# A change to a kernel

A Trainium2 kernel in Tile for eight cores. Each change is traced through the code before it is run; then its result is given, and at the end why.

## The inputs

From the reference program:

~~~python
D_MODEL = 1024
BATCH = 1
SEQ = 512
DEPTH = 2
N_A = DEPTH // 2
N_B = DEPTH - N_A
HG_HEADS = 8
HG_EXPAND = 128
HG_FDIM = HG_HEADS * HG_EXPAND
HG_HEAD_V = D_MODEL // HG_HEADS
HG_CHUNK = 64
DA_HEADS = 8
DA_HEAD_DIM = D_MODEL // (2 * DA_HEADS)
DA_V_DIM = 2 * DA_HEAD_DIM
DA_QDIM = DA_HEADS * 2 * DA_HEAD_DIM
DA_VDIM_TOTAL = DA_HEADS * DA_V_DIM
Q_BLOCK = 128
REL_BUCKETS = 32
REL_MAX_DIST = 128
D_FF = 2816
CONV_W = 3
EPS = 1e-6
kernel_name = 'yoco_hgrn2_diffattn_convffn'
_drawn_inputs = setup_float32
def setup_float32(seed: int = 0) -> dict:
    key = jax.random.key(0)
    ks = jax.random.split(key, 22)
    def nrm(k, shape, scale):
        return jax.random.normal(k, shape, jnp.float32) * scale
    def gain(k, shape):
        return 1.0 + nrm(k, shape, 0.02)
    D = D_MODEL
    return {
        'x': nrm(ks[0], (BATCH, SEQ, D), 1.0),
        'a_w_in': nrm(ks[1], (N_A, D, 3 * HG_FDIM + HG_HEADS * HG_HEAD_V), D ** -0.5),
        'a_w_out': nrm(ks[2], (N_A, HG_HEADS * HG_HEAD_V, D), (HG_HEADS * HG_HEAD_V) ** -0.5),
        'a_gnorm': gain(ks[3], (N_A, HG_HEADS * HG_HEAD_V)),
        'a_lb_logits': nrm(ks[4], (N_A + 1, HG_FDIM), 0.5),
        'b_w_q': nrm(ks[5], (N_B, D, DA_QDIM), D ** -0.5),
        'b_w_o': nrm(ks[6], (N_B, DA_VDIM_TOTAL, D), DA_VDIM_TOTAL ** -0.5),
        'b_lam_q1': nrm(ks[7], (N_B, DA_HEAD_DIM), 0.1),
        'b_lam_k1': nrm(ks[8], (N_B, DA_HEAD_DIM), 0.1),
        'b_lam_q2': nrm(ks[9], (N_B, DA_HEAD_DIM), 0.1),
        'b_lam_k2': nrm(ks[10], (N_B, DA_HEAD_DIM), 0.1),
        'b_subln': gain(ks[11], (N_B, DA_V_DIM)),
        'kv_norm': gain(ks[12], (D,)),
        'kv_w': nrm(ks[13], (D, DA_QDIM + DA_VDIM_TOTAL), D ** -0.5),
        'rel_table': nrm(ks[14], (REL_BUCKETS, DA_HEADS), 0.5),
        'norm_mix': gain(ks[15], (DEPTH, D)),
        'norm_ffn': gain(ks[16], (DEPTH, D)),
        'ffn_w_up': nrm(ks[17], (DEPTH, D, 2 * D_FF), D ** -0.5),
        'ffn_conv_w': nrm(ks[18], (DEPTH, CONV_W, 2 * D_FF), CONV_W ** -0.5),
        'ffn_conv_b': nrm(ks[19], (DEPTH, 2 * D_FF), 0.02),
        'ffn_w_down': nrm(ks[20], (DEPTH, D_FF, D), D_FF ** -0.5),
        'final_norm': gain(ks[21], (D,)),
    }
def setup_float32(seed=0):
    import zlib
    import numpy as np
    out = dict(_drawn_inputs(seed))
    spreads = {}
    factors = {'a_gnorm': 4.178,
     'b_lam_k1': 24.272,
     'b_lam_q2': 21.912,
     'b_lam_k2': 33.955,
     'b_subln': 24.53,
     'kv_norm': 4.083,
     'norm_ffn': 2.907,
     'final_norm': 7.537,
     'b_lam_q1': 8.0,
     'ffn_conv_b': 2.777}
    for name, (base, spread) in spreads.items():
        noise = np.random.default_rng([zlib.crc32(name.encode()), seed]).standard_normal(out[name].shape)
        drawn = base * np.exp(spread * noise) if base else spread * noise
        out[name] = __import__('jax').numpy.asarray(drawn.astype(out[name].dtype))
    for name, factor in factors.items():
        out[name] = (out[name] * factor).astype(out[name].dtype)
    return out
def setup_inputs():
    return {k: jnp.asarray(v).astype(jnp.bfloat16) for k, v in setup_float32(0).items()}
~~~

## The kernel

This version passes the check below. Parts that the changes do not touch are left out, as marked.

~~~python
import math
import numpy as np
import ml_dtypes
from concourse import mybir
import concourse.bass as bass
BF = mybir.dt.bfloat16
F32 = mybir.dt.float32
HF = mybir.dt.float16
U8 = mybir.dt.uint8
ALU = mybir.AluOpType
AF = mybir.ActivationFunctionType
AX = mybir.AxisListType
EPS = 1e-6
GROUPS = [list(range(8))]
LAMBDA_INIT = 0.8 - 0.6 * math.exp(-0.3 * 1)
# ... lines 16 to 29 left out
def _bucket(n):
# ... lines 31 to 33 left out
    v = np.log(np.float32(max(n, 1)) / np.float32(16)) / np.float32(math.log(128 / 16))
    return min(16 + int(np.float32(v) * np.float32(16)), 31)
def _consts():
    eye = np.eye(128, dtype=np.float32)
    anti = eye[::-1].copy()
# ... lines 39 to 52 left out
def kernel(tc, ins, outs):
    nc = tc.nc
    V, A, P, T, SP = nc.vector, nc.scalar, nc.gpsimd, nc.tensor, nc.sync
# ... lines 56 to 60 left out
    with (
        tc.sbuf_pool(name="w", bufs=1) as wp,
        tc.sbuf_pool(name="a", bufs=1) as ap_,
        tc.sbuf_pool(name="t", bufs=2) as tp,
        tc.tile_pool(name="dr", bufs=1, space=bass.MemoryType.DRAM) as dr,
        tc.tile_pool(name="psm", bufs=4, space=bass.MemoryType.PSUM) as psm,
        tc.tile_pool(name="pss", bufs=4, space=bass.MemoryType.PSUM) as pss,
    ):
        def mm():
            return psm.tile([128, 512], F32, name="mm", tag="mm")
        def sm():
            return pss.tile([128, 512], F32, name="sm", tag="sm")
        def smb():
            return pss.tile([128, 1024], BF, name="smb", tag="sm")
        xsb = wp.tile([128, 4, 1024], BF, name="xsb", tag="e0")
        xv = ins["x"][0].rearrange("(n p) d -> p n d", p=128)
        ident = wp.tile([128, 128], BF, name="ident")
# ... lines 78 to 87 left out
        ones = wp.tile([128, 128], BF, name="ones")
        onesf = wp.tile([128, 256], F32, name="onesf")
        negh = wp.tile([128, 4], F32, name="negh")
# ... lines 91 to 101 left out
        wdn = [wp.tile([128, 3, 1024], BF, name="wdn0"), None]
        def load_up(l):
            uv = ins["ffn_w_up"][l].rearrange("(k p) (g c) -> p g k c", p=128, g=2)
            for g in range(2):
                SP.dma_start(out=wup[l][:, g], in_=uv[:, g, :, ds(rk * 352, 352)])
        def load_dn(l):
            for j, m in enumerate(MS):
                SP.dma_start(out=wdn[l][0:m, j], in_=ins["ffn_w_down"][l][j * 128 : j * 128 + m, :])
        def load_in(s_):
            SP.dma_start(out=win[:, s_], in_=wiv[:, s_, :, ds(rk * 128, 128)])
        A.dma_start(out=stg[0:16, :], in_=ins["norm_mix"][:, :].rearrange("l (k p) -> (l k) p", p=128))
        A.dma_start(out=stg[16:24, :], in_=ins["kv_norm"][:].rearrange("(k p) -> k p", p=128))
        A.dma_start(out=stb[1:3, :], in_=ins["a_lb_logits"][:, :])
        A.dma_start(out=stb[0:1, :], in_=ins["a_gnorm"][:, :])
        P.dma_start(out=stc[0:12, :], in_=cw[:, ds(rkp * 352, 352)])
        P.dma_start(out=stc[12:16, :], in_=cb[:, ds(rkp * 352, 352)])
# ... lines 118 to 123 stand in the diff
        SP.dma_start(out=ident[:], in_=C["eye"][:, :])
        with tc.manual_schedule(engines={mybir.EngineType.SP}):
            for n in range(2):
                SP.dma_start(out=xsb[:, n, :], in_=xv[:, n, :])
            load_in(1)
            for n in range(2, 4):
                SP.dma_start(out=xsb[:, n, :], in_=xv[:, n, :])
            load_in(0)
            load_in(2)
            SP.dma_start(out=mask[:], in_=C["mask"][:, :])
            load_in(3)
            SP.dma_start(out=xc[:], in_=xv[:, :, ds(rk * 128, 128)])
            colw(wout, ins["a_w_out"][0])
            load_up(0)
            load_dn(0)
            SP.dma_start(out=onehot[:], in_=C["onehot"][:, :])
# ... lines 140 to 156 left out
        big = [[ap_.tile([128, 8, 256], HF, name=f"rx_{i}{h}") for h in H2] for i in range(5)]
# ... lines 158 to 160 left out
        s_o, s_x1, s_x2, s_x3 = [[ap_.tile([128, 8, 2], F32, name=f"sx_{i}{h}") for h in H2] for i in range(4)]
        shared = [t for lst in (*big, s_o, s_x1, s_x2, s_x3) for t in lst]
        with tc.collective(replica_groups=GROUPS, shared_outs=[t[:] for t in shared], sems=28) as cc:
# ... lines 164 to 170 left out
            def power(ss, n, dt=F32):
                r = tp.tile([128, n], dt, name=f"rs_r{n}", tag=f"rs_r{n}{dt}", bufs=4)
                P.tensor_tensor(r[:], ss, negh[:, 0:n], op=ALU.pow)
                return r
            def mean(ss, dim, n):
                t = tp.tile([128, n], F32, name=f"rs_t{n}", tag=f"rs_t{n}", bufs=3)
                V.tensor_scalar(t[:], ss, 1.0 / dim, EPS, op0=ALU.mult, op1=ALU.add)
                return t
            def bcast(r, n, name):
                ps = sm()
                for i in range(n):
                    T.matmul(ps[:, i * 128 : (i + 1) * 128], lhsT=r[:, i : i + 1].to_broadcast([128, 128]), rhs=ident[:], start=True, stop=True)
                rb = tp.tile([128, n * 128], F32, name=name, tag="rb", bufs=3)
                A.copy(rb[:], ps[:, 0 : n * 128])
                return rb
            def norm_a(recv, both=False):
                t = tp.tile([128, 2], F32, name="tot", tag="tot", bufs=3)
                V.reduce_sum(t[:], recv[:].rearrange("p r n -> p n r"), axis=AX.X)
                r = power(t[:], 2, HF)
                return r, t
            def send_ssq(dst, sq):
                ps = sm()
                for i in range(2):
                    T.matmul(ps[:, i : i + 1], lhsT=sq[:, i * 128 : (i + 1) * 128], rhs=ones[:, 0:1], start=True, stop=True)
                t = tp.tile([128, 2], F32, name="ssend", tag="ssend", bufs=4)
                V.tensor_scalar(t[:], ps[:, 0:2], 1.0 / 1024.0, EPS / 8.0, op0=ALU.mult, op1=ALU.add)
# ... lines 197 to 206 left out
            hT = wp.tile([128, 8, 512], HF, name="hT", tag="e1")
            ss0 = [tp.tile([128, 2], F32, name=f"ss0{h}", bufs=1) for h in H2]
            rst0, rb0 = [], []
            ld = tp.tile([128, 1], F32, name="ld", bufs=1)
            lt = tp.tile([128, 1], F32, name="lt", bufs=1)
# ... lines 212 to 214 left out
            for n in range(4):
                s_ = ap_.tile([128, 128], BF, name=f"scm{n}")
                P.memset(s_[:], 0.0)
                scm.append(s_)
            uu = {}
            for j in range(3):
                u = ap_.tile([128, 2, 514], HF, name=f"u{j}")
                P.memset(u[:, :, 0:2], 0.0)
                uu[0, j] = uu[1, j] = u
            qz = [[ap_.tile([128, 256], HF, name=f"qz{h}{c}") for c in range(2)] for h in H2]
            for h in H2:
                for c in range(2):
                    P.memset(qz[h][c][64 * (1 - c) : 64 * (1 - c) + 64, :], 0.0)
            diag = {}
            def make_diag(l, j, g):
                d = diag[l, j, g] = wp.tile([128, 3, 128], BF, name=f"diag{l}{j}{g}")
                for t in range(3):
                    P.tensor_scalar(d[:, t, :], ident[:], convw(l, j, t, g), None, op0=ALU.mult)
            def proj(seg, h):
                ps = mm()
                for k in range(8):
                    T.matmul(ps[:, 0:256], lhsT=win[:, seg, k, :], rhs=hT[:, k, h * 256 : (h + 1) * 256], start=(k == 0), stop=(k == 7))
                return ps
            pts = {}
            def x_t(n):
                pts[n] = smb()
                ptv = pts[n][:].rearrange("p (k t) -> p k t", k=8)
                for k in range(8):
                    T.transpose(ptv[:, k, :], xsb[:, n, k * 128 : (k + 1) * 128], ident[:])
            def x_e(n):
                ptv = pts[n][:].rearrange("p (k t) -> p k t", k=8)
                o_ = hT[:, :, n * 128 : (n + 1) * 128]
                V.tensor_tensor(o_[:, 0:5], ptv[:, 0:5], g0[:, 0:5].unsqueeze(2).to_broadcast([128, 5, 128]), op=ALU.mult)
                for k in range(5, 8):
                    A.activation(o_[:, k], ptv[:, k], AF.Copy, scale=g0[:, k : k + 1])
            def x_s(n):
                sc = ss0[n // 2][:, n % 2 : n % 2 + 1]
                jk = tp.tile([128, 1024], BF, name="junk", tag="junk")
                if n % 2:
                    V.scalar_tensor_tensor(jk[:], xsb[:, n], 1.0, xsb[:, n], op0=ALU.mult, op1=ALU.mult, accum_out=sc)
                else:
                    A.activation(jk[:], xsb[:, n], AF.Square, accum_out=sc)
            r0h = []
            def x_norm(h):
                t = mean(ss0[h][:], 1024.0, 2)
                r16 = power(t[:], 2, HF)
                rst0.append(power(t[:], 2))
                r0h.append(r16)
            th, kk, qs, eq, ek, vv, zq, zg, sgl = [], [], [], [], [], [], [], [], []
            bcum = ap_.tile([128, 512], F32, name="bcum")
            bv_ = bcum[:].rearrange("p (c t) -> p c t", t=64)
            gd = tp.tile([128, 8], F32, name="gd", bufs=1)
            G = wp.tile([128, 8], F32, name="G")
            dmid = []
            def gate_f(h):
                ps = proj(1, h)
                rb0.append(bcast(r0h[h], 2, f"rb0{h}"))
                z = tp.tile([128, 256], F32, name="zf", tag="z", bufs=4)
                V.tensor_tensor(z[:], ps[:, 0:256], rb0[h][:], op=ALU.mult)
                t = ap_.tile([128, 256], F32, name=f"th{h}")
                A.activation(t[:], z[:], AF.Tanh, scale=0.5)
                th.append(t)
            def gate_k(h):
                k_ = ap_.tile([128, 256], HF, name=f"kk{h}")
                V.tensor_scalar(k_[:], th[h][:], lan[:], la[:, 0:1], op0=ALU.mult, op1=ALU.add)
                kk.append(k_)
# ... lines 281 to 283 left out
            def in_ze(seg, h, lst):
                ps = zps[seg, h]
                z = ap_.tile([128, 256], F32, name=f"z{seg}{h}", tag=f"z{seg}{h}")
                V.tensor_tensor(z[:], ps[:, 0:256], rb0[h][:], op=ALU.mult)
                lst.append(z)
            def in_v(h):
                ps = mm()
                for n in range(2):
                    for k in range(8):
                        t0 = h * 256 + n * 128
                        T.matmul(ps[:, n * 128 : (n + 1) * 128], lhsT=hT[:, k, t0 : t0 + 128], rhs=win[:, 2, k, :], start=(k == 0), stop=(k == 7))
                vps_[h] = ps
            vps_ = {}
            def out_v(h):
                ps = vps_[h]
                for n in range(2):
                    v_ = ap_.tile([128, 128], HF, name=f"vv{h}{n}")
                    A.activation(v_[:], ps[:, n * 128 : (n + 1) * 128], AF.Copy, scale=rst0[h][:, n : n + 1])
                    vv.append(v_)
            lfs = []
            def decay_ln(h):
                lf = tp.tile([128, 256], F32, name="lf", tag="lf")
                A.activation(lf[:], th[h][:], AF.Ln, scale=la[:, 0:1], bias=la[:, 1:2])
                lfs.append(lf)
            def decay_scan(h):
                V.tensor_tensor_scan(
                    bcum[:, h * 256 : (h + 1) * 256], onesf[:], lfs[h][:],
                    0.0 if h == 0 else bcum[:, 255:256], op0=ALU.mult, op1=ALU.add,
                )
            def decay_mid(h):
                d = tp.tile([128, 256], F32, name="dd", tag="dd")
                cs = slice(4 * h, 4 * h + 4)
                V.tensor_tensor(d[:].rearrange("p (c t) -> p c t", t=64), bv_[:, cs, :], bv_[:, cs, 31:32].to_broadcast([128, 4, 64]), op=ALU.subtract)
                V.tensor_scalar(d[:], d[:], 85.0, -85.0, op0=ALU.min, op1=ALU.max)
                dmid.append(d)
                a0, a1 = (0, 3) if h == 0 else (3, 7)
                V.tensor_tensor(gd[:, a0:a1], bv_[:, a0 + 1 : a1 + 1, 31], bv_[:, a0:a1, 31], op=ALU.subtract)
            def decay_exp(h):
                d = dmid[h]
                a0, a1 = (0, 3) if h == 0 else (3, 7)
                e2 = ap_.tile([128, 256], BF, name=f"ek{h}")
                A.activation(e2[:], d[:], AF.Exp, scale=-1.0)
                A.activation(G[:, a0:a1], gd[:, a0:a1], AF.Exp)
                e1 = ap_.tile([128, 256], BF, name=f"eq{h}")
                A.activation(e1[:], d[:], AF.Exp)
                eq.append(e1)
                ek.append(e2)
            def silu_q(h):
                q_ = ap_.tile([128, 256], HF, name=f"qs{h}")
                A.activation(q_[:], zq[h][:], AF.Silu)
                qs.append(q_)
            def silu_g(h):
                sg = ap_.tile([128, 256], HF, name=f"sgl{h}")
                A.activation(sg[:], zg[h][:], AF.Silu)
                sgl.append(sg)
            x0 = wp.tile([128, 512], F32, name="x0")
            xg0 = wp.tile([128, 512], F32, name="xg0")
            def own_x():
                pt = smb()
                for n in range(4):
                    T.transpose(pt[:, n * 128 : (n + 1) * 128], xc[:, n, :], ident[:])
                A.copy(x0[:], pt[:, 0:512])
                A.activation(xg0[:], pt[:, 0:512], AF.Copy, scale=gf[0])
            state = [None, None]
            qe, ke, hops, sbs, kts = {}, {}, {}, {}, {}
            def recur_k(h):
                ke[h] = tp.tile([128, 256], BF, name="ke", tag="ke")
                V.tensor_tensor(ke[h][:], kk[h][:], ek[h][:], op=ALU.mult)
            def recur_t(h):
                for n in range(2):
                    pk = smb()
                    T.transpose(pk[:, 0:128], ke[h][:, n * 128 : (n + 1) * 128], ident[:])
                    kt = kts[2 * h + n] = tp.tile([128, 128], BF, name="kt", tag="kt")
                    V.tensor_copy(kt[:], pk[:, 0:128])
            def recur_s(gnn):
                for c in range(2):
# ... lines 360 to 362 left out
                    pkv = sm()
                    T.matmul(pkv[:, 0:128], lhsT=kts[gnn][c * 64 : c * 64 + 64, :], rhs=vv[gnn][c * 64 : c * 64 + 64, :], start=True, stop=True)
                    U = tp.tile([128, 128], F32, name="U", tag="U", bufs=3)
                    if gc == 0:
                        V.tensor_copy(U[:], pkv[:, 0:128])
                    else:
                        V.scalar_tensor_tensor(U[:], state[0][:], G[:, gc - 1 : gc], pkv[:, 0:128], op0=ALU.mult, op1=ALU.add)
                    state[0] = U
                    Sb = sbs[gc] = tp.tile([128, 128], BF, name="Sb", tag="Sb", bufs=7)
                    V.tensor_scalar_mul(Sb[:], U[:], G[:, gc : gc + 1])
            def recur_q(h):
                qe[h] = tp.tile([128, 256], BF, name="qe", tag="qe")
                V.tensor_tensor(qe[h][:], qs[h][:], eq[h][:], op=ALU.mult)
                hops[h] = mm()
                for n in range(2):
                    sl = slice(n * 128, (n + 1) * 128)
                    ps = sm()
                    T.matmul(ps[:, 0:128], lhsT=ke[h][:, sl], rhs=qe[h][:, sl], start=True, stop=True)
                    V.copy_predicated(scm[2 * h + n][:], mask[:], ps[:, 0:128])
            def recur_o(h):
                ops = hops[h]
                for n in range(2):
                    gnn = 2 * h + n
                    sl = slice(n * 128, (n + 1) * 128)
                    T.matmul(ops[:, sl], lhsT=vv[gnn][:], rhs=scm[gnn][:], start=True, stop=False)
                    for c in range(2):
                        gc = 2 * gnn + c
                        if gc > 0:
                            cs = slice(n * 128 + c * 64, n * 128 + c * 64 + 64)
                            T.matmul(ops[:, cs], lhsT=sbs[gc - 1][:], rhs=qe[h][:, cs], start=False, stop=(c == 1))
            def recur_out(h):
                og = ap_.tile([128, 256], HF, name=f"og{h}", tag=f"og{h}")
                V.scalar_tensor_tensor(og[:], hops[h][:, 0:256], gn, sgl[h][:], op0=ALU.mult, op1=ALU.mult)
                gather(r_o[h], og[:])
                sq = tp.tile([128, 256], BF, name="sq", tag="sq")
                A.activation(sq[:], hops[h][:, 0:256], AF.Square)
                return lambda: send_ssq(s_o[h], sq)
            vecb = wp.tile([128, 24], F32, name="vecb")
            def foldw(w, c0):
                for k in range(0, 8, 2):
                    P.tensor_tensor(w[:, k : k + 2, :].bitcast(HF), w[:, k : k + 2, :], vecb[:, c0 + k : c0 + k + 2].unsqueeze(2).to_broadcast([128, 2, 128]), op=ALU.mult)
            x1 = [ap_.tile([128, 256], F32, name=f"x1{h}") for h in H2]
# ... lines 405 to 407 left out
            def mix(h, mid=None):
                ps = mm()
                for k in range(8):
                    T.matmul(ps[:, 0:256], lhsT=wout[:, k, :], rhs=r_o[h][:, k, :], start=(k == 0), stop=(k == 7))
# ... lines 412 to 415 left out
                V.tensor_tensor(t1[:], ps[:, 0:256], rb[:], op=ALU.mult)
                xs = xs1[h] = ap_.tile([128, 256], HF, name=f"xs1{h}")
                V.scalar_tensor_tensor(xs[:], t1[:], gf[0], xg0[:, h * 256 : (h + 1) * 256], op0=ALU.mult, op1=ALU.add)
                gather(r_x1[h], xs[:])
                return t1
            def mix_x(h, t1):
                V.tensor_tensor(x1[h][:], t1[:], x0[:, h * 256 : (h + 1) * 256], op=ALU.add)
                sq = tp.tile([128, 256], BF, name="sq", tag="sq")
                A.activation(sq[:], x1[h][:], AF.Square)
                return lambda: send_ssq(s_x1[h], sq)
# ... lines 426 to 429 left out
            def up(l, h, j, g):
# ... lines 431 to 435 left out
                for k in range(8):
                    T.matmul(psv[0:m, g, :], lhsT=wup[l][:, g, k, j * 128 : j * 128 + m], rhs=rx[:, k, :], start=(k == 0), stop=(k == 7))
                if g == 1 and j == 0:
                    rbf[l, h] = bcast(rbf[l, h], 2, f"rbf{l}{h}")
                if g == 1:
                    u, rb = uu[l, j], rbf[l, h]
                    V.tensor_tensor(u[0:m, :, 2 + h * 256 : 258 + h * 256], psv[0:m], rb[0:m].unsqueeze(1).to_broadcast([m, 2, 256]), op=ALU.mult)
            def conv(l, h, j, pe=False):
                m, u = MS[j], uu[l, j]
                t0 = h * 256
                hj = ap_.tile([128, 256], HF, name=f"hh{l}{h}{j}", tag=f"hh{h}{j}")
                hhs[l, h, j] = hj
                sg = tp.tile([128, 256], HF, name="sgf", tag="sgf", bufs=3)
                cp = sm()
                cpv = cp[:].rearrange("p (g t) -> p g t", g=2)
                for g in range(2 if pe else 1):
                    for t in range(3):
                        T.matmul(cpv[0:m, g, :], lhsT=diag[l, j, g][0:m, t, 0:m], rhs=u[0:m, g, t0 + t : t0 + t + 256], start=(t == 0), stop=(t == 2))
                if pe:
                    A.activation(sg[0:m], cpv[0:m, 0, :], AF.Silu, bias=convb(l, j, 0)[0:m])
                    V.scalar_tensor_tensor(hj[0:m], cpv[0:m, 1, :], convb(l, j, 1)[0:m], sg[0:m], op0=ALU.add, op1=ALU.mult)
                    return
                c = tp.tile([128, 256], F32, name="cv", tag="cv", bufs=3)
                cl = tp.tile([128, 256], HF, name="cl", tag="cl", bufs=3)
                A.activation(c[0:m], u[0:m, 1, t0 : t0 + 256], AF.Identity, scale=convw(l, j, 0, 1)[0:m], bias=convb(l, j, 1)[0:m])
                for t in (1, 2):
                    o_ = cl if t == 2 else c
                    V.scalar_tensor_tensor(o_[0:m], u[0:m, 1, t0 + t : t0 + t + 256], convw(l, j, t, 1)[0:m], c[0:m], op0=ALU.mult, op1=ALU.add)
                A.activation(sg[0:m], cpv[0:m, 0, :], AF.Silu, bias=convb(l, j, 0)[0:m])
                V.tensor_tensor(hj[0:m], cl[0:m], sg[0:m], op=ALU.mult)
            x2 = [ap_.tile([128, 256], F32, name=f"x2{h}") for h in H2]
            ysa = wp.tile([128, 2, 8, 256], HF, name="ysa", tag="e0")
            pd0 = {}
            def down0_a(h, mid=None):
                pd0[h] = [mm() for _ in range(4)]
                for s2 in range(4):
                    if mid and s2 == 2:
                        mid()
                    psv = pd0[h][s2][:].rearrange("p (g t) -> p g t", g=2)
                    for si in range(2):
                        for j in (0, 1):
                            c0 = (2 * s2 + si) * 128
                            T.matmul(psv[:, si, :], lhsT=wdn[0][0 : MS[j], j, c0 : c0 + 128], rhs=hhs[0, h, j][0 : MS[j]], start=(j == 0 and si == 0), stop=False)
            def down0_b(h):
                ys = ysa[:, h]
                m = MS[2]
                for s2 in range(4):
                    psv = pd0[h][s2][:].rearrange("p (g t) -> p g t", g=2)
                    for si in range(2):
                        c0 = (2 * s2 + si) * 128
                        T.matmul(psv[:, si, :], lhsT=wdn[0][0:m, 2, c0 : c0 + 128], rhs=hhs[0, h, 2][0:m], start=False, stop=(si == 1))
                    if s2 % 2:
                        V.tensor_copy(ys[:, 2 * s2 : 2 * s2 + 2, :], psv)
                    else:
                        A.copy(ys[:, 2 * s2 : 2 * s2 + 2, :], psv)
# ... lines 491 to 493 left out
            nlam = wp.tile([128, 1], F32, name="nlam")
            sgain = wp.tile([128, 1], F32, name="sgain")
            def attn_params():
                for c0, w_ in ((0, 512), (512, 128)):
                    ps = sm()
                    T.matmul(ps[0:1, 0:w_], lhsT=tab[:], rhs=onehot[:, c0 : c0 + w_], start=True, stop=True)
                    V.tensor_copy(brow[:, c0 : c0 + w_], ps[0:1, 0:w_])
                bdr = dr.tile([1, 640], BF, name="bdr")
                SP.dma_start(out=bdr[:], in_=brow[:])
                base = bdr[:]
                SP.dma_start(out=bt[:], in_=bass.AP(tensor=base.tensor, offset=base.offset, ap=[[1, 128], [1, 512]]))
            ls = tp.tile([128, 2], F32, name="ls", bufs=1)
            le = tp.tile([128, 2], F32, name="le", bufs=1)
            def attn_lam_a():
                lp = tp.tile([128, 2, 64], F32, name="lp", bufs=1)
                lv4 = lamv[:].rearrange("p (a b) c -> p a b c", b=2)
                V.tensor_tensor(lp[:], lv4[:, :, 0, :], lv4[:, :, 1, :], op=ALU.mult)
                V.reduce_sum(ls[:], lp[:], axis=AX.X)
                V.tensor_scalar(sgain[:], subln, 1.0 - LAMBDA_INIT, 0.0, op0=ALU.mult, op1=ALU.add)
            def attn_lam_b():
                A.activation(le[:], ls[:], AF.Exp)
            def attn_lam_c():
                V.tensor_tensor(nlam[:], le[:, 1:2], le[:, 0:1], op=ALU.subtract)
                V.tensor_scalar(nlam[:], nlam[:], LAMBDA_INIT, 0.0, op0=ALU.subtract, op1=ALU.add)
            def sum0(h):
                ps = sm()
                for k in range(8):
                    T.matmul(ps[:, 0:256], lhsT=ident[:], rhs=r_y0[h][:, k, :], start=(k == 0), stop=(k == 7))
                xs = ap_.tile([128, 256], HF, name=f"xs2{h}")
                V.tensor_tensor(xs[:], ps[:, 0:256], x1[h][:], op=ALU.add)
                gather(r_x2[h], xs[:])
                V.tensor_tensor(x2[h][:], ps[:, 0:256], x1[h][:], op=ALU.add)
                sq = tp.tile([128, 256], BF, name="sq", tag="sq")
                A.activation(sq[:], x2[h][:], AF.Square)
                return lambda: send_ssq(s_x2[h], sq)
# ... lines 529 to 535 stand in the diff
            akq = {}
            def attn_kq(h):
                rx = r_x2[h]
                wk_, wq_ = [w[:].bitcast(HF) for w in (wk, wq)]
                ps = akq[h] = sm()
                for k in range(8):
                    T.matmul(ps[:, 0:256], lhsT=wk_[:, k, :], rhs=rx[:, k, :], start=(k == 0), stop=(k == 7))
                for k in range(8):
                    T.matmul(ps[:, 256:512], lhsT=wq_[:, k, :], rhs=rx[:, k, :], start=(k == 0), stop=(k == 7))
            rav = {}
            def attn_kqe(h):
                ps = akq[h]
                r16, t_ = ra[h]
                rb = bcast(r16, 2, f"rba{h}")
                rav[h] = power(t_[:], 2)
                for c in range(2):
                    pr = slice(64 * c, 64 * c + 64)
                    V.tensor_tensor(qz[h][c][pr, :], ps[pr, 256:512], rb[pr, :], op=ALU.mult)
                V.tensor_tensor(kT[:, h * 256 : (h + 1) * 256], ps[:, 0:256], rb[:], op=ALU.mult)
            avp = {}
            def attn_pv(h):
                rx = r_x2[h]
                ps = avp[h] = sm()
                for n in range(2):
                    for k in range(8):
# ... lines 561 to 570 stand in the diff
                W = (i + 1) * 128
                sps = [mm(), mm()]
                mx = tp.tile([128, 2], F32, name="mx", tag="mx")
                l_ = tp.tile([128, 2], F32, name="l_", tag="l_")
                pe = []
                for c in range(2):
# ... lines 577 to 583 stand in the diff
            def attn_t(h, n):
# ... lines 585 to 631 stand in the diff
                A.activation(g2[:], x2[h][:], AF.Copy, scale=gf[1])
                xg2[h] = g2
            def attn_proj(h):
                ps = mm()
                for k in range(8):
                    T.matmul(ps[:, 0:256], lhsT=wo[:, k, :], rhs=r_o2[h][:, k, :], start=(k == 0), stop=(k == 7))
                xs = ap_.tile([128, 256], HF, name=f"xs3{h}")
                V.scalar_tensor_tensor(xs[:], ps[:, 0:256], gf[1], xg2[h][:], op0=ALU.mult, op1=ALU.add)
                gather(r_x3[h], xs[:])
                xb = ap_.tile([128, 256], HF, name=f"x3b{h}")
                V.tensor_tensor(xb[:], ps[:, 0:256], x2[h][:], op=ALU.add)
                x3b[h] = xb
                sq = tp.tile([128, 256], BF, name="sq", tag="sq")
                A.activation(sq[:], xb[:], AF.Square)
                return lambda: send_ssq(s_x3[h], sq)
            ysb = wp.tile([128, 2, 2, 1024], HF, name="ysb", tag="e1")
            def down1(h):
                ys = ysb[:, h]
                m = MS[2]
                pd = {}
                def lead(n, c):
                    cs = slice(c * 512, (c + 1) * 512)
                    ts = slice(n * 128, (n + 1) * 128)
                    ps = pd[n, c] = mm()
                    T.matmul(ps[:], lhsT=x3b[h][:, ts], rhs=place[:, cs], start=True, stop=False)
                    for j in range(2):
                        T.matmul(ps[:], lhsT=hhs[1, h, j][0 : MS[j], ts], rhs=wdn[1][0 : MS[j], j, cs], start=False, stop=False)
                def last(n, c):
                    cs = slice(c * 512, (c + 1) * 512)
                    ts = slice(n * 128, (n + 1) * 128)
                    T.matmul(pd[n, c][:], lhsT=hhs[1, h, 2][0:m, ts], rhs=wdn[1][0:m, 2, cs], start=False, stop=True)
                    if c:
                        V.tensor_copy(ys[:, n, cs], pd[n, c][:])
# ... lines 665 to 678 stand in the diff
                for g in range(4):
                    T.matmul(ps[0:64, 0:256], lhsT=fold[:, 3 - g : 67 - g], rhs=r_y1[h][:, n, g * 256 : (g + 1) * 256], start=(g == 0), stop=(g == 3))
                jk = tp.tile([64, 256], BF, name="jk3", tag="jk3")
                fs = tp.tile([64, 1], F32, name="fs", tag="fs")
# ... lines 683 to 692 stand in the diff
                SP.dma_start(
                    out=out_flat.rearrange("(q r p c) -> q p r c", q=4, r=8, p=64)[q], in_=r_f[q][0:64].bitcast(BF)
                )
            wsrc = wp.tile([128, 512], BF, name="wsrc")
            V.memset(wsrc[:], 0.0)
            def warm(n):
                ps = mm()
                for i in range(n):
                    T.matmul(ps[:], lhsT=ident[:], rhs=wsrc[:], start=True, stop=True)
            def conv_cols():
                vps = smb()
                for j, m in enumerate(MS):
                    T.transpose(vps[0:m, j * 16 : j * 16 + 16], stc[:, j * 128 : j * 128 + m], ident[0:16, 0:16])
                V.tensor_copy(vc[:, 0:2, :].rearrange("p j c -> p (j c)"), vps[:, 0:32])
                V.tensor_copy(vc[0:96, 2, :], vps[0:96, 32:48])
            def param_cols():
                vps = smb()
                T.transpose(vps[:, 0:24], stg[:], ident[0:24, 0:24])
                V.tensor_copy(vec[:, 0:24], vps[:, 0:24])
                P.tensor_copy(identh[:], ident[:])
            def param_cols2():
                vps = smb()
                T.transpose(vps[:, 0:6], stb[:], ident[0:6, 0:6])
                V.tensor_copy(vec[:, 24:30], vps[:, 0:6])
                V.tensor_tensor(ld[:], col(25), col(26), op=ALU.subtract)
                A.activation(lt[:], ld[:], AF.Tanh, scale=0.5)
                V.tensor_scalar(la[:, 0:1], lt[:], -0.25, 0.25, op0=ALU.mult, op1=ALU.add)
                V.tensor_scalar(la[:, 1:2], la[:, 0:1], -1.0, 1.0, op0=ALU.mult, op1=ALU.add)
                V.tensor_scalar(lan[:], la[:, 0:1], -1.0, 0.0, op0=ALU.mult, op1=ALU.add)
            def kv_gain():
                V.tensor_copy(vecb[:], vec[:, 0:24])
                V.tensor_scalar(vecb[:, 8:16], vecb[:, 8:16], 0.125, 0.0, op0=ALU.mult, op1=ALU.add)
# ... lines 725 to 735 left out
            with tc.manual_schedule(engines={ET.PE, ET.DVE, ET.Activation, ET.Pool, ET.SP}):
# ... lines 737 to 755 left out
                A.preload_act_table_set("natural_log_exp_and_others")
# ... lines 757 to 783 left out
                A.preload_act_table_set("silu_and_others")
# ... lines 785 to 806 left out
                q1 = recur_out(1)
                foldw(wq, 8)
                t10 = mix(0, q1)
                q0 = mix_x(0, t10)
                warm(3)
                mix_norm(1)
                t11 = mix(1, q0)
                ffn_norm(0, 0, s_x1[0])
                q1 = mix_x(1, t11)
                up(0, 0, 0, 0)
                attn_params()
                attn_lam_a()
                q1()
                up(0, 0, 0, 1)
                ffn_norm(0, 1, s_x1[1])
                foldw(wv, 16)
                place = wp.tile([128, 1024], BF, name="place", tag="e3")
                wdn[1] = wp.tile([128, 3, 1024], BF, name="wdn1", tag="e2")
                late_loads()
                up(0, 0, 1, 0)
                conv(0, 0, 0)
                up(0, 0, 1, 1)
                up(0, 0, 2, 0)
                conv(0, 0, 1)
                up(0, 0, 2, 1)
                up(0, 1, 0, 0)
                conv(0, 0, 2)
                up(0, 1, 0, 1)
                down0_a(0)
                down0_b(0)
                up(0, 1, 1, 0)
# ... lines 838 to 851 stand in the diff
                attn_kqe(0)
                down0_b(1)
                attn_pv(0)
                attn_pve(0)
                attn_lam_c()
                attn_s(0, 0)
                attn_s(0, 1)
                attn_t(0, 0)
                attn_t(0, 1)
                attn_x(0)
                q1 = sum0(1)
# ... lines 863 to 871 stand in the diff
                attn_pve(1)
                attn_s(1, 0)
                attn_s(1, 1)
                attn_x(1)
                q0 = attn_proj(0)
# ... lines 877 to 893 stand in the diff
                up(1, 0, 1, 1)
                q1()
                up(1, 0, 2, 0)
                conv(1, 0, 1)
                up(1, 0, 2, 1)
                ffn_norm(1, 1, s_x3[1])
# ... lines 900 to 915 stand in the diff
~~~

## The check

Each version is built for the chip and then run in the instruction-level simulator with its race detector on. The run must end, and the outputs must be finite and agree with the reference within bounds. A version can fail by a data race, a semaphore race, a deadlock, NaN or inf, wrong values, a read of memory that it has not written, or a refusal by the build. The simulator fills memory that was never written with NaN and refuses most reads of bytes that still belong to an earlier tile. Tile gives a tile its slot at its first write; tiles of one tag take their slots in the order in which the code first writes them, while other ready work may be reordered; a deadlock over slots is found when the kernel is built.

## Change 1, to the kernel above

~~~diff
--- before.py
+++ after.py
@@ -118,6 +118,8 @@
         P.dma_start(out=stb[3:4, :], in_=ins["b_subln"][:, :])
         P.dma_start(out=stb[4:6, :], in_=ins["norm_ffn"][:, :])
         identh = wp.tile([128, 128], HF, name="identh")
+        epsc = wp.tile([128, 1], F32, name="epsc")
+        P.memset(epsc[:], EPS)
         P.memset(negh[:], -0.5)
         P.memset(ones[:], 1.0)
         P.memset(onesf[:], 1.0)
@@ -529,7 +531,7 @@
             kT = wp.tile([128, 512], HF, name="kT")
             av, ra = [], {}
             x3b, xg2 = {}, {}
-            oraw, osq = {}, {}
+            avo = {}
             WKV = {}
             def attn_norm(h):
                 ra[h] = norm_a(s_x2[h], True)
@@ -561,10 +563,9 @@
                         T.matmul(ps[:, n * 128 : (n + 1) * 128], lhsT=rx[:, k, n * 128 : (n + 1) * 128], rhs=wv[:].bitcast(HF)[:, k, :], start=(k == 0), stop=(k == 7))
             def attn_pve(h):
                 for n in range(2):
-                    v_ = ap_.tile([128, 128], BF, name=f"av{h}{n}")
+                    v_ = ap_.tile([128, 128], HF, name=f"av{h}{n}")
                     A.activation(v_[:], avp[h][:, n * 128 : (n + 1) * 128], AF.Copy, scale=rav[h][:, n : n + 1])
                     av.append(v_)
-                osq[h] = tp.tile([128, 2], F32, name="oss", tag="oss")
             sav = {}
             def attn_s(h, n):
                 i = 2 * h + n
@@ -577,7 +578,7 @@
                     T.matmul(sps[c][:, 0:W], lhsT=anti[:], rhs=bt[:, 512 - W : 512], start=True, stop=False)
                     T.matmul(sps[c][:, 0:W], lhsT=qz[h][c][:, n * 128 : (n + 1) * 128], rhs=kT[:, 0:W], start=False, stop=True)
                     V.tensor_reduce(mx[:, c : c + 1], sps[c][:, 0:W], axis=AX.X, op=ALU.max, negate=True)
-                    p_ = tp.tile([128, 512], BF, name=f"pe{c}", tag=f"pe{c}")
+                    p_ = tp.tile([128, 512], HF, name=f"pe{c}", tag=f"pe{c}")
                     A.activation(p_[:, 0:W], sps[c][:, 0:W], AF.Exp, bias=mx[:, c : c + 1], accum_out=l_[:, c : c + 1])
                     pe.append(p_)
                 sav[h, n] = (pe, l_)
@@ -585,47 +586,40 @@
                 i = 2 * h + n
                 W = (i + 1) * 128
                 pe, l_ = sav[h, n]
-                aT = []
-                for c in range(2):
-                    aps = smb()
-                    for j in range(i + 1):
-                        T.transpose(aps[:, j * 128 : (j + 1) * 128], pe[c][:, j * 128 : (j + 1) * 128], ident[:])
-                    t = tp.tile([128, 512], BF, name="aT", tag=f"aT{c}")
-                    if c:
-                        A.copy(t[:, 0:W], aps[:, 0:W])
-                    else:
-                        V.tensor_copy(t[:, 0:W], aps[:, 0:W])
-                    aT.append(t)
+                dg = [tp.tile([128, 128], HF, name=f"dg{c}", tag=f"dg{c}") for c in range(2)]
                 rl = tp.tile([128, 2], F32, name="rl", tag="rl")
                 V.reciprocal(rl[:], l_[:])
-                V.tensor_tensor(rl[:, 1:2], rl[:, 1:2], nlam[:], op=ALU.mult)
-                sav[h, n] = (aT, rl)
+                V.tensor_scalar(dg[0][:], identh[:], rl[:, 0:1], None, op0=ALU.mult)
+                V.tensor_scalar(dg[1][:], identh[:], rl[:, 1:2], nlam[:], op0=ALU.mult, op1=ALU.mult)
+                aps = sm()
+                for j in range(i + 1):
+                    js = slice(j * 128, (j + 1) * 128)
+                    for c in range(2):
+                        T.matmul(aps[:, js], lhsT=pe[c][:, js], rhs=dg[c][:], start=(c == 0), stop=(c == 1))
+                aT = tp.tile([128, 512], HF, name="aT", tag="aT")
+                h_ = W if i == 0 else W // 2
+                V.tensor_copy(aT[:, 0:h_], aps[:, 0:h_])
+                if h_ < W:
+                    A.copy(aT[:, h_:W], aps[:, h_:W])
+                sav[h, n] = aT
             def attn_v(h, n):
                 i = 2 * h + n
-                aT, rl = sav[h, n]
-                ops = sm()
-                for c in (1, 0):
-                    for j in range(i + 1):
-                        T.matmul(ops[:, c * 128 : (c + 1) * 128], lhsT=aT[c][:, j * 128 : (j + 1) * 128], rhs=av[j][:], start=(j == 0), stop=(j == i))
-                o2 = tp.tile([128, 128], F32, name="o2", tag="o2")
-                V.tensor_scalar_mul(o2[:], ops[:, 128:256], rl[:, 1:2])
-                ob = tp.tile([128, 128], F32, name="ob", tag="ob", bufs=3)
-                V.scalar_tensor_tensor(ob[:], ops[:, 0:128], rl[:, 0:1], o2[:], op0=ALU.mult, op1=ALU.add)
-                jk = tp.tile([128, 128], BF, name="jk2", tag="jk2")
-                A.activation(jk[:], ob[:], AF.Square, accum_out=osq[h][:, n : n + 1])
-                oraw[h, n] = ob
-            ros = {}
-            def attn_rs(h):
-                ros[h] = power(mean(osq[h][:], 128.0, 2)[:], 2)
+                aT = sav[h, n]
+                if n == 0:
+                    avo[h] = sm()
+                for j in range(i + 1):
+                    T.matmul(avo[h][:, n * 128 : (n + 1) * 128], lhsT=av[j][:], rhs=aT[:, j * 128 : (j + 1) * 128], start=(j == 0), stop=(j == i))
             def attn_out(h):
-                ro = ros[h]
+                o = avo[h][:, 0:256]
+                sq = tp.tile([128, 256], BF, name="sq", tag="sq")
+                A.activation(sq[:], o, AF.Square)
+                ps = sm()
+                T.matmul(ps[:, 0:256], lhsT=ones[:], rhs=sq[:], start=True, stop=True)
+                lg = tp.tile([128, 256], F32, name="lg", tag="lg")
+                A.activation(lg[:], ps[:, 0:256], AF.Ln, scale=1.0 / 128.0, bias=epsc[:])
+                A.activation(lg[:], lg[:], AF.Exp, scale=-0.5)
                 og = ap_.tile([128, 256], HF, name=f"og2{h}")
-                ps = pss.tile([128, 1024], HF, name="smh", tag="sm")
-                for n in range(2):
-                    on = tp.tile([128, 128], HF, name="on", tag="on")
-                    V.tensor_scalar_mul(on[:], oraw[h, n][:], ro[:, n : n + 1])
-                    T.transpose(ps[:, n * 128 : (n + 1) * 128], on[:], identh[:])
-                A.activation(og[:], ps[:, 0:256], AF.Copy, scale=sgain[:])
+                V.scalar_tensor_tensor(og[:], o, sgain[:], lg[:], op0=ALU.mult, op1=ALU.mult)
                 gather(r_o2[h], og[:])
             def attn_x(h):
                 g2 = ap_.tile([128, 256], F32, name=f"xg2{h}", tag=f"z3{h}")
@@ -665,14 +659,7 @@
                         xchg(r_y1[h][:, n, :], ys[:, n, :], rearrange="R (S i) c -> S (R i) c")
                     else:
                         A.copy(ys[:, n, cs], pd[n, c][:])
-                lead(0, 0)
-                lead(0, 1)
-                last(0, 0)
-                last(0, 1)
-                lead(1, 0)
-                last(1, 0)
-                lead(1, 1)
-                last(1, 1)
+                return lead, last
             def final(q):
                 h, n = divmod(q, 2)
                 ps = sm()
@@ -683,10 +670,9 @@
                 A.activation(jk[:], ps[0:64, 0:256], AF.Square, accum_out=fs[:])
                 p2 = sm()
                 T.matmul(p2[0:64, 0:1], lhsT=m4[:], rhs=fs[:], start=True, stop=True)
-                t = tp.tile([64, 1], F32, name="ft", tag="ft")
-                V.tensor_scalar(t[:], p2[0:64, 0:1], 1.0 / 1024.0, EPS, op0=ALU.mult, op1=ALU.add)
                 rf = tp.tile([64, 1], F32, name="fr", tag="fr")
-                P.tensor_tensor(rf[:], t[:], negh[0:64, 0:1], op=ALU.pow)
+                A.activation(rf[:], p2[0:64, 0:1], AF.Ln, scale=1.0 / 1024.0, bias=epsc[0:64])
+                A.activation(rf[:], rf[:], AF.Exp, scale=-0.5)
                 fo = ap_.tile([64, 256], HF, name=f"fo{q}")
                 V.scalar_tensor_tensor(fo[:].bitcast(BF), ps[0:64, 0:256], rf[:], fgain[:], op0=ALU.mult, op1=ALU.mult)
                 xchg(r_f[q][0:64], fo[:], repeat="R p f -> S p R f")
@@ -838,14 +824,12 @@
                 conv(0, 1, 0)
                 up(0, 1, 1, 1)
                 up(0, 1, 2, 0)
+                conv(0, 1, 1)
                 q0 = sum0(0)
-                conv(0, 1, 1)
                 up(0, 1, 2, 1)
                 q0()
-                down0_a(1)
-                attn_norm(0)
-                conv(0, 1, 2)
-                A.preload_act_table_set("exp_and_others")
+                down0_a(1, lambda: (attn_norm(0), conv(0, 1, 2)))
+                A.preload_act_table_set("natural_log_exp_and_others")
                 attn_lam_b()
                 make_diag(1, 2, 1)
                 attn_kq(0)
@@ -863,9 +847,8 @@
                 attn_v(0, 0)
                 attn_v(0, 1)
                 q1()
-                attn_rs(0)
+                attn_out(0)
                 attn_norm(1)
-                attn_out(0)
                 attn_kq(1)
                 attn_kqe(1)
                 attn_pv(1)
@@ -877,17 +860,16 @@
                 attn_t(1, 0)
                 q0()
                 attn_t(1, 1)
-                A.preload_act_table_set("silu_and_others")
                 attn_v(1, 0)
                 attn_v(1, 1)
+                attn_out(1)
+                A.preload_act_table_set("silu_and_others")
                 ffn_norm(1, 0, s_x3[0])
                 ps = sm()
                 T.matmul(ps[0:64, 0:256], lhsT=sel4[:], rhs=fg4[:], start=True, stop=True)
                 V.tensor_copy(fgain[:], ps[0:64, 0:256])
-                attn_rs(1)
                 up(1, 0, 0, 0)
                 up(1, 0, 0, 1)
-                attn_out(1)
                 up(1, 0, 1, 0)
                 conv(1, 0, 0)
                 q1 = attn_proj(1)
@@ -900,16 +882,33 @@
                 up(1, 1, 0, 0)
                 conv(1, 0, 2)
                 up(1, 1, 0, 1)
-                down1(0)
+                lead, last = down1(0)
+                lead(0, 0)
+                lead(0, 1)
+                last(0, 0)
+                last(0, 1)
+                lead(1, 0)
+                last(1, 0)
+                lead(1, 1)
+                last(1, 1)
                 up(1, 1, 1, 0)
                 conv(1, 1, 0)
                 up(1, 1, 1, 1)
                 up(1, 1, 2, 0)
                 conv(1, 1, 1)
                 up(1, 1, 2, 1)
+                lead, last = down1(1)
+                lead(0, 0)
+                conv(1, 1, 2, True)
+                lead(0, 1)
+                lead(1, 0)
+                A.preload_act_table_set("natural_log_exp_and_others")
                 final(0)
-                conv(1, 1, 2, True)
+                last(0, 0)
+                last(0, 1)
+                lead(1, 1)
+                last(1, 0)
+                last(1, 1)
                 final(1)
-                down1(1)
                 final(2)
                 final(3)
~~~

### Trace

1. The hunks in order.
 - `epsc` [128,1] F32 gets a Pool memset.
 - `oraw, osq` become `avo`.
 - `av` becomes HF and the `oss` tile goes.
 - `pe` becomes HF.
 - `attn_t` gets diagonals `dg0/dg1`, one `sm()` bank and one HF `aT`. `attn_v` writes `avo[h]`, a `sm()` tile held over both n. `attn_rs` goes, and `attn_out` uses Square, a ones matmul, Ln and Exp.
 - `down1` returns `lead, last`.
 - `final` replaces Pool pow with Ln and Exp.
 - The schedule moves `conv(0,1,1)`, places `attn_norm(0)` and `conv(0,1,2)` inside `down0_a(1)`, changes table preloads, moves `attn_out`, and unrolls `down1` around `final`.

2. `epsc`: who writes it before its first read? `P.memset(epsc[:], EPS)` stands in the preamble, and its readers are ACT biases in `attn_out` and `final`. It is never rewritten. `epsc[0:64]` matches the 64 partitions of `p2[0:64, 0:1]`.

3. `attn_t` algebra. `lhsT=pe[c][:, js]` is [query, key] and `rhs=dg[c]` is [query, query'], so the product is [key, query'] = p/l. c=0 starts the group and c=1 adds `p1*nlam/l1`. `nlam` is le1 - le0 - LAMBDA_INIT, which carries the minus sign, as the removed `rl[:,1:2]*nlam` did. For i=0, W=128 and h_=128, so only DVE copies. For i=1, W=256 with halves of 128. For i=3, W=512 with halves of 256, filling one 2 KiB bank.

4. Does a later `start` in the same bank destroy earlier columns? The Trainium skill's PSUM page says `first_mm` clears bits over the bank, not data. Each js group is complete (c=0, then c=1) before the next j starts, so no open group loses its bits. In `attn_v`, n=0 ends with j==i before n=1 starts, so its columns also survive.

5. DVE and ACT both read `aps`, one bank, at disjoint columns. Is that a bank conflict? Both accesses are of one Tile tensor, whose same-bank accesses by two engines are serialised. In `attn_out`, ACT reads `o` for Square, and DVE reads it only after Ln and Exp produce `lg`; that data chain separates them.

6. `attn_v`: `lhsT=av[j]` is [key, v] and `rhs=aT` js is [key, query], giving [v, query]. At (0,0), j=0 uses av[0]; at (1,1), j=0..3 uses av[0..3], all appended by `attn_pve(0)` and `attn_pve(1)`. Both operands are HF. The result is already transposed, so the old transposes are not needed. The ones matmul sums squares over the 128 v partitions and broadcasts to all rows; `scale=1.0/128.0` and `epsc` give mean plus EPS. Exp(-0.5 ln) is the inverse root. `sgain` is per v, which is now the partition. The shape of `og` [128,256] is unchanged.

7. Operands: `tensor_scalar` for dg[1] takes `rl[:,1:2]` and `nlam[:]`, both F32 and so of the same dtype, as the skill's scalar operand rule demands. `scalar_tensor_tensor` has one PSUM tensor (`o`) and one SBUF tensor (`lg`). `identh` is written by `P.tensor_copy(identh[:], ident[:])` in `param_cols`; that function's call site is left out, and the removed `attn_out` was an earlier reader of it.

8. Range: can dg[1] exceed fp16? Its value is nlam/l1, with l1 between about 1 and 512. `b_lam_*` are scaled by 8, 24.272, 21.912 and 33.955, so the dot q1·k1 has spread about 0.8*2.43*8 = 15.5 and q2·k2 about 2.19*3.40*8 = 59.5. A positive dot above about 11 would give exp above 65504, an infinite diagonal and NaN from inf times 0. The old code kept `rl*nlam` in F32. The actual dots depend on the draw and cannot be formed here. The old kernel squared in F32, so its passing argues against values near e^59, but not against e^15. This stays an open risk. For moderate lambda, fp16 is finer than the former bf16.

9. PSUM slots, tag sm with four. `avo[0]` first writes in `attn_v(0,0)`; before its release come `q1()` (one tile) and the ones matmul (one). `attn_kq(1)` is later. `avo[1]` has only its own `ps` before release. At most three are live, so no cycle forms.

10. Tag mm with four. `down0_a(1)` writes two tiles, then `attn_norm(0)` and `conv(0,1,2)` run, then two more. conv takes sm. The last `up` evacuation is ahead on DVE, so slots free without the later matmuls. Is there a wait cycle with remote `s_x2[0]`? `q0()` issues the send before `down0_a(1)`, so every core has sent before it blocks. `hhs[0,1,2]` exists before `down0_b(1)`. `conv(0,1,1)` needs `up(0,1,1,1)`, which is earlier.

11. `down1(1)`: leads (0,0), (0,1), (1,0) hold three mm slots, and `lead(1,1)` takes the fourth. `final` and conv take sm. `hhs[1,1,2]` comes from `conv(1,1,2,True)` before the first `last`. `last(n,0)` precedes `last(n,1)` for both n, so `ys[:, n]` is whole when `xchg` sends it. `final(0)` and `final(1)` need `down1(0)`, sent long before; `final(2)` and `final(3)` follow both new sends. The order is the same on all cores.

12. SBUF rotation. `sq`, two buffers: `q1()` consumes sum0(1)'s before `attn_out(0)`, and `q0()` consumes attn_proj(0)'s before `attn_out(1)`. `aT`, two buffers: (0,0) and (0,1) are both read before `attn_t(1,0)`. `pe` has two buffers per c. Space: two aT tags of 2 KiB become one; o2, ob, jk2, on go; dg adds 1 KiB and lg 2 KiB. The sum falls.

13. Activation tables: `natural_log_exp_and_others` has both Exp and Ln. `conv(0,1,2)` Silu precedes that preload, `attn_out(1)` precedes the silu preload, and `conv(1,1,2,True)` precedes the last one. Order on ACT is strict FIFO, so each function meets its set.

14. The forecast is a pass. The riskiest new access is the cross-engine read of `aps`, closed by bank-level serialisation within the tensor. What remains is the fp16 range of dg[1], possible but undecided by the inputs; if met, it would show as NaN.

Verdict before the run: it passes the check (chance of passing: 73 in 100).

### Result

The version produced NaN or inf.

~~~text
concourse.bass_interp.WorkerFailure: Worker process crashed during simulation: 1 (exit code 1), 2 (exit code 1), 3 (exit code 1), 4 (exit code 1), 5 (exit code 1), 6 (exit code 1), 7 (exit code 1), 8 (exit code 1)
Worker 1 raised bass_rust.NonfiniteError: dg1_1164 has 128 nonfinite elements, 0.78125%
(The other workers' errors are in this exception's `raised`, and on stderr.)
~~~

## Trying a fix

Step 8's open risk is the fault: `dg1_1164` has exactly the 128 diagonal elements of 16384 nonfinite (0.78125%), so `nlam` is finite and nlam/l1 overflows fp16. `aT` holds the same magnitudes, and needs bf16's range too.

~~~diff
--- before.py
+++ after.py
@@ -587,5 +587,5 @@
                 W = (i + 1) * 128
                 pe, l_ = sav[h, n]
-                dg = [tp.tile([128, 128], HF, name=f"dg{c}", tag=f"dg{c}") for c in range(2)]
+                dg = [tp.tile([128, 128], BF if c else HF, name=f"dg{c}", tag=f"dg{c}") for c in range(2)]
                 rl = tp.tile([128, 2], F32, name="rl", tag="rl")
                 V.reciprocal(rl[:], l_[:])
@@ -597,5 +597,5 @@
                     for c in range(2):
                         T.matmul(aps[:, js], lhsT=pe[c][:, js], rhs=dg[c][:], start=(c == 0), stop=(c == 1))
-                aT = tp.tile([128, 512], HF, name="aT", tag="aT")
+                aT = tp.tile([128, 512], BF, name="aT", tag="aT")
                 h_ = W if i == 0 else W // 2
                 V.tensor_copy(aT[:, 0:h_], aps[:, 0:h_])
~~~

Both places that store the lambda-weighted probabilities get an fp32-sized exponent; the sums between and after them are fp32 in PSUM, and `sq` is bf16. Tile sizes do not change, and the kernel already multiplies HF by BF in `conv` and `down1`. The coarser `aT` matches the old rounding, and the norm removes most of the diagonal's rounding. What remains is Ln on a very large mean square, and a fault hidden later in the run. Chance of passing: 80 in 100.

The patched version stopped with an error in the simulator.

~~~text
concourse.bass_interp.WorkerFailure: Worker process crashed during simulation: 1 (exit code 1), 2 (exit code 1), 3 (exit code 1), 4 (exit code 1), 5 (exit code 1), 6 (exit code 1), 7 (exit code 1), 8 (exit code 1)
Worker 1 raised AssertionError: Valid range for Ln on the Scalar Engine is [-1.8446744073709552e19, 1.8446744073709552e19], got 7.69551e31
(The other workers' errors are in this exception's `raised`, and on stderr.)
~~~

### A second try, on top of the first

The first try cured its fault: every `dg1` passed, and a fault it hid now shows. The message gives Ln's range as up to 1.8446744073709552e19 (2^64) and a value of 7.69551e31. That fits `attn_out`: lambda above 65504 times l1 makes `o` huge, and the line `A.activation(lg[:], ps[:, 0:256], AF.Ln, ...)`, added by change 1, takes its mean square; the old Pool pow had no such range. Shrinking the squares before the Ln serves whether raw or affine input is tested. Scaling in Square by 2^-32 multiplies them by 2^-64, so 7.69551e31 becomes about 4.2e12, or 5.3e14 before the division by 128. EPS must carry 2^-64 as well, in its own column, since `final` keeps `epsc`. The inverse root grows by 2^32, which `sgain` cancels.

~~~diff
--- before.py
+++ after.py
@@ -121,4 +121,6 @@
         epsc = wp.tile([128, 1], F32, name="epsc")
         P.memset(epsc[:], EPS)
+        epsa = wp.tile([128, 1], F32, name="epsa")
+        P.memset(epsa[:], EPS * 2.0 ** -64)
         P.memset(negh[:], -0.5)
         P.memset(ones[:], 1.0)
@@ -512,5 +514,5 @@
                 V.tensor_tensor(lp[:], lv4[:, :, 0, :], lv4[:, :, 1, :], op=ALU.mult)
                 V.reduce_sum(ls[:], lp[:], axis=AX.X)
-                V.tensor_scalar(sgain[:], subln, 1.0 - LAMBDA_INIT, 0.0, op0=ALU.mult, op1=ALU.add)
+                V.tensor_scalar(sgain[:], subln, (1.0 - LAMBDA_INIT) * 2.0 ** -32, 0.0, op0=ALU.mult, op1=ALU.add)
             def attn_lam_b():
                 A.activation(le[:], ls[:], AF.Exp)
@@ -613,9 +615,9 @@
                 o = avo[h][:, 0:256]
                 sq = tp.tile([128, 256], BF, name="sq", tag="sq")
-                A.activation(sq[:], o, AF.Square)
+                A.activation(sq[:], o, AF.Square, scale=2.0 ** -32)
                 ps = sm()
                 T.matmul(ps[:, 0:256], lhsT=ones[:], rhs=sq[:], start=True, stop=True)
                 lg = tp.tile([128, 256], F32, name="lg", tag="lg")
-                A.activation(lg[:], ps[:, 0:256], AF.Ln, scale=1.0 / 128.0, bias=epsc[:])
+                A.activation(lg[:], ps[:, 0:256], AF.Ln, scale=1.0 / 128.0, bias=epsa[:])
                 A.activation(lg[:], lg[:], AF.Exp, scale=-0.5)
                 og = ap_.tile([128, 256], HF, name=f"og2{h}")
~~~

The factor is a power of two and cancels exactly in the algebra, EPS included; the scaled EPS, about 5.4e-26, is a normal fp32 number. The reported value falls millions of times below the limit, which leaves room for larger queries. The only printed reader of `sgain` is `attn_out`. The cost is one [128,1] tile. `final` takes Ln of ordinary stream values. What remains is accuracy, or a race later in the run that two early stops hid. Chance of passing: 80 in 100.

The patched version passed the check.

The patched version passed; it was not run on a chip. The patch cures both range faults and gives up the fp16 precision of `dg[1]` and `aT`. The four schedule hunks of change 1 were not run singly. "Every `dg1` passed" claims too much: the second run stopped at a Ln, and that in `attn_out(0)` comes after only `attn_t(0, 0)` and `attn_t(0, 1)`. That no other line reads `sgain` was checked on printed lines only.

## Why change 1 failed

Two range rules decide the case. fp16 holds no finite value above 65504, and a tile that stores a product needs a dtype with the product's range. `rl` is at most 1, since each row's largest exponential is 1, and an infinite `nlam` would have made the bf16 `dg[1]` nonfinite too, which the second run got past; so both factors were finite in F32 and only the store overflowed. The second rule is the simulator's bound of 2^64 on Ln, which for a mean square means a root mean square of at most 2^32.

Before the change `rl[:, 1:2]*nlam` stayed in F32 and scaled the PSUM product into the F32 tile `o2`, and `power` took the inverse root on Pool without Ln.

The first rule comes from the dtype in the code and the first message, the second from the assertion. A chip is likely harmed by the first fault too: the value has no finite fp16 form and feeds a matmul against zeros. That was not run. The bound on Ln is shown only as the simulator's; no run shows what a chip's Ln returns above it.

The trace in hindsight. Step 8 found the first fault, and step 14 set it aside as "possible but undecided by the inputs". The threshold (about 11) and the spreads (15.5 and 59.5) recount correctly.

They were not weighed. The q2·k2 dot alone exceeds 11 with a chance of about 43%, and q1·k1 with about 24%, so roughly 56% of draws cross the threshold for l1 = 1. The F32 squares of the earlier kernel rule out only exponents beyond about 44; with those excluded, about 43% still cross, so 73 for a pass was too high.

The second fault was missed. Steps 6 and 13 checked the algebra of Ln and Exp and their table set, but not the size of Ln's input. Step 14 was therefore wrong to name only the fp16 range as what remains, and to call the read of `aps` the riskiest point. Read as a mean square, the reported value gives a root mean square of 8.8e15, about e^36.7. It lies inside the band from 11 to 44 and far above Ln's limit near e^22. The first try's forecast named a large mean square as a remaining risk, yet left it unguarded.

To carry over. When a change moves an F32 per-row scale into an fp16 tile, or replaces a pow by Ln and Exp, bound the values from the printed input factors, exponentials included, and let the odds of passing 65504, or 2^64 at the Ln, set the forecast.
